# A change to a kernel

A Trainium2 kernel in Tile for eight cores. Each change is traced through the code before it is run; then its result is given, and at the end why.

## The inputs

From the reference program:

~~~python
D_MODEL = 1024
BATCH = 1
SEQ = 512
DEPTH = 1
D_CONV = 1024
CONV_K = 31
D_RNN = 1280
LRU_HEADS = 16
LRU_BLOCK = D_RNN // LRU_HEADS
LRU_CONV_K = 4
LRU_C = 8.0
D_FF = ((int(math.ceil(8 * D_MODEL / 3)) + 255) // 256) * 256
IN_SPLITS = (2 * D_CONV, D_RNN, D_RNN, D_MODEL, D_MODEL)
D_IN = sum(IN_SPLITS)
EPS = 1e-6
kernel_name = "hybrid_conformer_conv_rglru_gated_block"
_drawn_inputs = setup_float32
def setup_float32(seed: int = 0) -> dict:
    key = jax.random.key(0)
    ks = jax.random.split(key, 32)
    f32 = jnp.float32
    L = DEPTH
    def nrm(k, shape, fan_in, scale=1.0):
        return jax.random.normal(k, shape, f32) * (scale * fan_in ** -0.5)
    def small(k, shape, s=0.02):
        return jax.random.normal(k, shape, f32) * s
    x = jax.random.normal(ks[0], (BATCH, SEQ, D_MODEL), f32)
    a0 = jax.random.uniform(ks[16], (L, D_RNN), f32, 0.9, 0.999)
    lru_lambda = jnp.log(a0) - jnp.log1p(-a0)
    return {
        "x": x,
        "norm1_g": 1.0 + small(ks[1], (L, D_MODEL)),
        "w_in": nrm(ks[2], (L, D_MODEL, D_IN), D_MODEL),
        "b_in": small(ks[3], (L, D_IN)),
        "conv_dw_w": nrm(ks[4], (L, CONV_K, D_CONV), CONV_K),
        "conv_dw_b": small(ks[5], (L, D_CONV)),
        "conv_ln_g": 1.0 + small(ks[6], (L, D_CONV)),
        "conv_ln_b": small(ks[7], (L, D_CONV)),
        "conv_w_out": nrm(ks[8], (L, D_CONV, D_MODEL), D_CONV),
        "conv_b_out": small(ks[9], (L, D_MODEL)),
        "lru_conv_w": nrm(ks[10], (L, LRU_CONV_K, D_RNN), LRU_CONV_K),
        "lru_conv_b": small(ks[11], (L, D_RNN)),
        "lru_wa": nrm(ks[12], (L, LRU_HEADS, LRU_BLOCK, LRU_BLOCK), LRU_BLOCK),
        "lru_ba": small(ks[13], (L, D_RNN)),
        "lru_wx": nrm(ks[14], (L, LRU_HEADS, LRU_BLOCK, LRU_BLOCK), LRU_BLOCK),
        "lru_bx": small(ks[15], (L, D_RNN)),
        "lru_lambda": lru_lambda,
        "lru_w_out": nrm(ks[17], (L, D_RNN, D_MODEL), D_RNN),
        "w_mix_out": nrm(ks[18], (L, D_MODEL, D_MODEL), D_MODEL),
        "norm2_g": 1.0 + small(ks[19], (L, D_MODEL)),
        "ffn_w1": nrm(ks[20], (L, D_MODEL, D_FF), D_MODEL),
        "ffn_w3": nrm(ks[21], (L, D_MODEL, D_FF), D_MODEL),
        "ffn_w2": nrm(ks[22], (L, D_FF, D_MODEL), D_FF),
        "norm_f_g": 1.0 + small(ks[23], (D_MODEL,)),
    }
def setup_float32(seed=0):
    import zlib
    import numpy as np
    out = dict(_drawn_inputs(seed))
    spreads = {}
    factors = {'norm1_g': 5.179,
     'b_in': 2.971,
     'conv_dw_b': 16.362,
     'conv_ln_g': 40.078,
     'conv_ln_b': 42.212,
     'conv_b_out': 30.379,
     'lru_conv_b': 11.073,
     'lru_ba': 41.321,
     'lru_bx': 35.742,
     'norm2_g': 16.303,
     'norm_f_g': 24.489}
    for name, (base, spread) in spreads.items():
        noise = np.random.default_rng([zlib.crc32(name.encode()), seed]).standard_normal(out[name].shape)
        drawn = base * np.exp(spread * noise) if base else spread * noise
        out[name] = __import__('jax').numpy.asarray(drawn.astype(out[name].dtype))
    for name, factor in factors.items():
        out[name] = (out[name] * factor).astype(out[name].dtype)
    return out
def setup_inputs():
    return {k: jnp.asarray(v).astype(jnp.bfloat16) for k, v in setup_float32(0).items()}
~~~

## The kernel

This version passes the check below. Lines that stand in the diff are not repeated here, as marked.

~~~python
from concourse import bass, mybir
# ... lines 2 to 7 stand in the diff
GROUPS = [list(range(8))]
EPS = 1e-6
def input_shard_spec():
    return {
        "conv_dw_w": (None, None, EIGHT),
        "conv_dw_b": (None, EIGHT),
        "lru_conv_w": (None, None, EIGHT),
        "lru_conv_b": (None, EIGHT),
        "lru_wa": (None, EIGHT, None, None),
        "lru_wx": (None, EIGHT, None, None),
        "lru_ba": (None, EIGHT),
        "lru_bx": (None, EIGHT),
        "lru_lambda": (None, EIGHT),
        "ffn_w1": (None, None, EIGHT),
        "ffn_w3": (None, None, EIGHT),
        "ffn_w2": (None, EIGHT, None),
    }
def bc(ap, dim, n):
    a = ap.unsqueeze(dim)
    shape = list(a.shape)
    shape[dim] = n
    return a.broadcast_to(shape)
def kernel(tc, ins, outs):
    nc = tc.nc
    out = outs[0]
    from contextlib import ExitStack
# ... lines 34 to 40 stand in the diff
                     xc="x0", xg="hT0", xn="hT1", un="hT2", ma="hT3", mb="hT4", squ="hT5", sqx="hT6", x2r="hT7",
# ... lines 42 to 48 stand in the diff
            return PS.tile(list(shape), dt, name="ps", tag="ps")
        def mm(o, l, r, start, stop, **kw):
            nc.tensor.matmul(o, lhsT=l, rhs=r, start=start, stop=stop, skip_group_check=True, **kw)
        rcv_g = sb([128, 8, 2, 64], BF, "rcv_g")
        rcv_h = [sb([80, 8, 64], BF, f"rcv_h{h}") for h in range(2)]
        rcv_u = sb([128, 8, 64], BF, "rcv_u")
        rcv_x = [sb([128, 8, 2, 64], BF, f"rcv_x{i}") for i in range(4)]
        rcv_r = sb([128, 8, 64], F32, "rcv_r")
        NP = ((0, 256), (256, 128), (384, 128))
        rcv_f = [sb([128, 8, n], BF, f"rcv_f{i}") for i, (o, n) in enumerate(NP)]
        rcv_o = [sb([128, 8, 256], BF, f"rcv_o{i}") for i in range(2)]
        shared = [rcv_g, *rcv_h, rcv_u, *rcv_x, rcv_r, *rcv_f, *rcv_o]
        cc = es.enter_context(
            tc.collective(replica_groups=GROUPS, shared_outs=[t[:] for t in shared], sems=len(shared))
        )
        nsem = [0]
        def a2a(dst, src):
            s = cc.sems[nsem[0]]
            nsem[0] += 1
            inc = cc.remote_dma_broadcast_einops(dst, src, remote_sem=s, rearrange="R p S f -> S p R f")
            cc.wait_inc(s, inc, acquire=[dst])
        def ag(dst, src):
            s = cc.sems[nsem[0]]
            nsem[0] += 1
            inc = cc.remote_dma_broadcast_einops(dst, src, remote_sem=s, repeat="R p f -> S p R f")
            cc.wait_inc(s, inc, acquire=[dst])
        r1 = sb([8, 128], BF, "r1")
# ... lines 76 to 88 stand in the diff
        nc.gpsimd.memset(U[:, :, 0:32], 0.0)
# ... lines 90 to 113 stand in the diff
            n = 8 // pieces
            for i in range(pieces):
                nc.sync.dma_start(out=t[:, i * n:(i + 1) * n, :],
                                  in_=w_in[:, i * n:(i + 1) * n, bass.ds(pid * per + off, per)])
# ... lines 118 to 125 stand in the diff
        lw = sb([80, 16, 1024], BF, "lw")
        lwv = ins["lru_w_out"][0].rearrange("(r h p) c -> p h r c", p=80, h=2)
# ... lines 128 to 166 stand in the diff
            c = sb([w, n], F32, name)
            nc.vector.tensor_copy(out=c[:], in_=t[:])
            return c
        ss = [sb([128, 1], F32, f"ss{i}") for i in range(4)]
# ... lines 171 to 214 stand in the diff
        t1 = sb([80, 2], F32, "t1")
        t2 = sb([80, 2], F32, "t2")
        lam = cB[:, 4:6]
# ... lines 218 to 229 stand in the diff
            for k in range(4):
# ... lines 231 to 279 stand in the diff
            for j in range(4):
# ... lines 281 to 293 stand in the diff
        for h in range(2):
            nc.vector.tensor_tensor(out=IX[h][:], in0=IX[h][:], in1=V[h][:], op=ALU.mult)
# ... lines 296 to 308 stand in the diff
            gel = sb([80, 512], BF, f"gel{h}")
            nc.scalar.activation(out=gel[:], in_=trg[h][:80, :], func=AF.Gelu_apprx_tanh, bias=cA[:, 2 + h:3 + h])
# ... lines 311 to 343 stand in the diff
        nc.vector.tensor_tensor(out=xc[:], in0=rcv_u[:], in1=bc(mu[:], 1, 8), op=ALU.subtract)
        var = sb([128, 64], F32, "var")
        nc.vector.tensor_tensor(out=mu[:], in0=mu[:], in1=mu[:], op=ALU.mult)
        nc.vector.scalar_tensor_tensor(out=var[:], in0=ps_sq[:, 0:64], scalar=1.0 / 1024, in1=mu[:], op0=ALU.mult,
# ... lines 348 to 353 stand in the diff
        rv = sb([128, 64], F32, "rv")
        nc.vector.reciprocal(out=rv[:], in_=var[:])
        xn = sb([128, 8, 64], BF, "xn")
        un = sb([128, 8, 64], BF, "un")
        for q in range(2):
            k4 = slice(4 * q, 4 * q + 4)
            nc.vector.tensor_tensor(out=xn[:, k4, :], in0=xg[:, k4, :], in1=bc(rv[:], 1, 4), op=ALU.mult)
# ... lines 361 to 366 stand in the diff
        mb = sb([128, 8, 64], BF, "mb")
        nc.vector.tensor_tensor(out=mb[:], in0=v3(ps_b), in1=gate[:, 8:16, :], op=ALU.mult)
        ps_a = ps()
        for c in range(8):
            mm(ps_a[:, c * 64:(c + 1) * 64], bout[:, c * 128:(c + 1) * 128], ones[0:1, 0:64], c == 0, False)
        for q in range(2):
            for k in range(4 * q, 4 * q + 4):
                for c in range(8):
                    mm(ps_a[:, c * 64:(c + 1) * 64], cw[:, k, c * 128:(c + 1) * 128], un[:, k, :], False, k == 7)
        ma = sb([128, 8, 64], BF, "ma")
        for q in range(2):
# ... lines 378 to 397 stand in the diff
            mm(ps_v[:, 0:64], ones[:], sqx[:, r, :], r == 0, r == 7)
        rstd = sb([128, 64], F32, "rstd")
# ... lines 400 to 417 stand in the diff
                ffn_up(fi, (2 * i, 2 * i + 1))
        fT = []
        for fi, (o, n) in enumerate(FT):
            ffn_up(fi, (6, 7))
            s1 = sb([n, 512], F32, f"s1_{fi}")
            s3 = sb([n, 512], BF, f"s3_{fi}")
            f = sb([n, 512], BF, f"fT{fi}")
            nc.vector.tensor_tensor(out=s1[:], in0=up[fi][0][:n, :], in1=rB_[:n, :], op=ALU.mult)
            sl = sb([n, 512], BF, f"sl_{fi}")
            nc.scalar.activation(out=sl[:], in_=s1[:], func=AF.Silu)
            nc.vector.tensor_tensor(out=s3[:], in0=up[fi][1][:n, :], in1=rB_[:n, :], op=ALU.mult)
# ... lines 429 to 439 stand in the diff
            tn = [ps() for _ in range(8 // per)]
            for fi in range(3):
                for s in range(8):
                    for h in range(2):
                        mm(tn[s // per][64 * h:64 * (h + 1), (s % per) * cn:(s % per + 1) * cn],
                           fT[fi][:, s * 64:(s + 1) * 64], w2[fi][:, h * 512 + co:h * 512 + co + cn],
                           fi == 0 and s % per == 0, fi == 2, tile_position=(0, 64 * h))
            for j, t in enumerate(tn):
                o = sf[:, per * j:per * j + per, :]
                i_ = t[:].rearrange("p (b c) -> p b c", b=per)
                if j % 2 == 0:
                    nc.scalar.copy(out=o, in_=i_)
                else:
                    nc.vector.tensor_copy(out=o, in_=i_)
            a2a(rcv_f[nn][:], sf[:])
        ps_p = ps()
        jo = sb([128, 512], BF, "jo")
# ... lines 457 to 464 stand in the diff
        nc.scalar.activation(out=ro[:], in_=ps_p[:, 0:1], func=AF.Sqrt, scale=1.0 / 1024, bias=epst[:])
        nc.vector.reciprocal(out=ro[:], in_=ro[:])
        snd_o = sb([128, 512], BF, "snd_o")
# ... lines 468 to 475 stand in the diff
                eng.dma_start(out=ov[:, :, h * 512 + q * 256:h * 512 + q * 256 + 256],
                              in_=rcv_o[q][64 * h:64 * (h + 1), :, :])
~~~

## The check

Each version is built for the chip and then run in the instruction-level simulator with its race detector on. The run must end, and the outputs must be finite and agree with the reference within bounds. A version can fail by a data race, a semaphore race, a deadlock, NaN or inf, wrong values, a read of memory that it has not written, or a refusal by the build. The simulator fills memory that was never written with NaN and refuses most reads of bytes that still belong to an earlier tile. Tile gives a tile its slot at its first write; tiles of one tag take their slots in the order in which the code first writes them, while other ready work may be reordered; a deadlock over slots is found when the kernel is built.

## Change 1, to the kernel above

~~~diff
--- before.py
+++ after.py
@@ -2,6 +2,7 @@
 from concourse.masks import make_identity
 AF = mybir.ActivationFunctionType
 ALU = mybir.AluOpType
+E = mybir.EngineType
 BF = mybir.dt.bfloat16
 F32 = mybir.dt.float32
 EIGHT = ("core_a", "core_b", "hbm")
@@ -34,7 +35,7 @@
     with ExitStack() as es:
         es.enter_context(nc.allow_low_precision("bf16 activations"))
         es.enter_context(nc.allow_non_contiguous_dma("weight slices"))
-        es.enter_context(tc.manual_schedule(engines={mybir.EngineType.PE, mybir.EngineType.Activation}))
+        es.enter_context(tc.manual_schedule(engines={E.PE, E.Activation, E.DVE, E.Pool}))
         P = es.enter_context(tc.sbuf_pool(name="sb", bufs=1))
         PS = es.enter_context(tc.psum_pool(name="ps", bufs=8))
         reuse = dict(hs="junk0", gel0="junk1", gel1="thg", snd_h0="s8a", snd_h1="s8b",
@@ -42,7 +43,7 @@
                      s1_0="x0", s1_1="x1", s1_2="x2", s3_0="hT0", s3_1="hT1", s3_2="hT2", sl_0="hT3", sl_1="hT4",
                      sl_2="s8a", fT0="a_sb", fT1="u2", fT2="s8b", snd_f0="T0", snd_f1="T1", snd_f2="A0",
                      jo="hT5", snd_o="hT1", th00="x0", th01="x1", th10="x2", th11="x3", tha="y0",
-                     snd_g="y1")
+                     snd_g="y1", mw2="U", mw6="junk0", w1_0="w_gab")
         def sb(shape, dt, name):
             return P.tile(shape, dt, name=name, tag=reuse.get(name, name))
         def ps(shape=(128, 512), dt=F32):
@@ -76,13 +77,20 @@
         nc.scalar.dma_start(out=r1[:], in_=ins["norm1_g"][0].rearrange("(k p) -> k p", p=128))
         rA = sb([14, 80], BF, "rA")
         rB = sb([6, 80], BF, "rB")
-        nc.scalar.dma_start(out=rA[4:12, :], in_=ins["lru_conv_w"][0].rearrange("k (h p) -> (k h) p", p=80))
-        nc.scalar.dma_start(out=rA[12:14, :], in_=ins["lru_conv_b"][0].rearrange("(h p) -> h p", p=80))
         rC = sb([34, 128], BF, "rC")
         rD = sb([26, 128], BF, "rD")
         x_sb = [sb([128, 1024], BF, f"x{i}") for i in range(4)]
         for i in range(4):
             nc.sync.dma_start(out=x_sb[i][:], in_=ins["x"][0, i * 128:(i + 1) * 128, :])
+        nc.sync.dma_start(out=rA[4:12, :], in_=ins["lru_conv_w"][0].rearrange("k (h p) -> (k h) p", p=80))
+        nc.sync.dma_start(out=rA[12:14, :], in_=ins["lru_conv_b"][0].rearrange("(h p) -> h p", p=80))
+        pid = nc.sync.partition_id()
+        b_in = ins["b_in"]
+        for j, c in ((0, 2048), (2, 3328)):
+            nc.sync.dma_start(out=rA[j:j + 2, :],
+                              in_=b_in[0, bass.ds(pid * 160 + c, 160)].rearrange("(h p) -> h p", p=80))
+        epst = sb([128, 1], F32, "epst")
+        nc.gpsimd.memset(epst[:], EPS)
         ident = sb([128, 128], BF, "ident")
         make_identity(nc, ident[:])
         U = sb([128, 4, 540], BF, "U")
@@ -90,24 +98,15 @@
         zp = [sb([80, 515], BF, f"zp{h}") for h in range(2)]
         for h in range(2):
             nc.gpsimd.memset(zp[h][:, 0:3], 0.0)
-        pg = nc.gpsimd.partition_id()
-        b_in = ins["b_in"]
-        for j, c in ((0, 2048), (2, 3328)):
-            nc.gpsimd.dma_start(out=rA[j:j + 2, :],
-                                in_=b_in[0, bass.ds(pg * 160 + c, 160)].rearrange("(h p) -> h p", p=80))
+        W4 = sb([128, 4, 8], F32, "W4")
+        nc.gpsimd.memset(W4[:], 0.0)
         for o, n in ((4, "lru_lambda"), (0, "lru_ba"), (2, "lru_bx")):
             nc.gpsimd.dma_start(out=rB[o:o + 2, :], in_=ins[n][0].rearrange("(h p) -> h p", p=80))
+        nc.gpsimd.dma_start(out=rC[0:31, :], in_=ins["conv_dw_w"][0])
+        nc.gpsimd.dma_start(out=rC[31:32, :], in_=ins["conv_dw_b"][:, :])
         wab = [sb([80, 2, 80], BF, n) for n in ("lwa", "lwx")]
         for t, n in zip(wab, ("lru_wa", "lru_wx")):
             nc.gpsimd.dma_start(out=t[:], in_=ins[n][0].rearrange("h i j -> i h j"))
-        nc.gpsimd.dma_start(out=rC[0:31, :], in_=ins["conv_dw_w"][0])
-        nc.gpsimd.dma_start(out=rC[31:32, :], in_=ins["conv_dw_b"][:, :])
-        for j, c in ((32, 0), (33, 1024)):
-            nc.gpsimd.dma_start(out=rC[j:j + 1, :], in_=b_in[:, bass.ds(pg * 128 + c, 128)])
-        nc.gpsimd.dma_start(out=rD[0:2, :], in_=b_in[0, bass.ds(pg * 256 + 4608, 256)].rearrange("(b p) -> b p", p=128))
-        for o, n in ((2, "conv_ln_g"), (10, "conv_ln_b"), (18, "norm2_g")):
-            nc.gpsimd.dma_start(out=rD[o:o + 8, :], in_=ins[n][0].rearrange("(k p) -> k p", p=128))
-        pid = nc.sync.partition_id()
         w_in = ins["w_in"][0].rearrange("(k p) c -> p k c", p=128)
         def win(off, per, name, pieces):
             t = sb([128, 8, per], BF, name)
@@ -118,8 +117,11 @@
             return t
         w_rx = win(2048, 160, "w_rx", 2)
         w_a = win(0, 128, "w_a", 2)
+        for j, c in ((32, 0), (33, 1024)):
+            nc.sync.dma_start(out=rC[j:j + 1, :], in_=b_in[:, bass.ds(pid * 128 + c, 128)])
         w_g = win(1024, 128, "w_g", 2)
         w_rg = win(3328, 160, "w_rg", 2)
+        nc.sync.dma_start(out=rD[0:2, :], in_=b_in[0, bass.ds(pid * 256 + 4608, 256)].rearrange("(b p) -> b p", p=128))
         w_gab = win(4608, 256, "w_gab", 2)
         x_own = sb([64, 1024], BF, "x_own")
         nc.sync.dma_start(out=x_own[:], in_=ins["x"][0, bass.ds(pid * 64, 64), :])
@@ -128,39 +130,33 @@
         for h in range(2):
             for i in range(2):
                 nc.sync.dma_start(out=lw[:, h * 8 + i * 4:h * 8 + i * 4 + 4, :], in_=lwv[:, h, i * 4:(i + 1) * 4, :])
+        bout = sb([1, 1024], BF, "bout")
+        nc.sync.dma_start(out=bout[:], in_=ins["conv_b_out"][:, :])
         cw = sb([128, 8, 1024], BF, "cw")
         cwv = ins["conv_w_out"][0].rearrange("(k p) c -> p k c", p=128)
-        mw = sb([128, 8, 1024], BF, "mw")
+        for i in range(4):
+            nc.sync.dma_start(out=cw[:, i * 2:(i + 1) * 2, :], in_=cwv[:, i * 2:(i + 1) * 2, :])
         mwv = ins["w_mix_out"][0].rearrange("(k p) c -> p k c", p=128)
-        for t, v in ((cw, cwv), (mw, mwv)):
-            for i in range(4):
-                nc.sync.dma_start(out=t[:, i * 2:(i + 1) * 2, :], in_=v[:, i * 2:(i + 1) * 2, :])
-        bout = sb([1, 1024], BF, "bout")
-        nc.sync.dma_start(out=bout[:], in_=ins["conv_b_out"][:, :])
-        w1 = sb([128, 8, 352], BF, "w1")
-        w3 = sb([128, 8, 352], BF, "w3")
-        for i in range(2):
-            for t, n in ((w1, "ffn_w1"), (w3, "ffn_w3")):
-                v = ins[n][0].rearrange("(k p) c -> p k c", p=128)
-                nc.sync.dma_start(out=t[:, i * 4:(i + 1) * 4, :], in_=v[:, i * 4:(i + 1) * 4, :])
-        FT = ((0, 128), (128, 128), (256, 96))
-        w2 = [sb([n, 1024], BF, f"w2_{i}") for i, (o, n) in enumerate(FT)]
-        for t, (o, n) in zip(w2, FT):
-            nc.sync.dma_start(out=t[:], in_=ins["ffn_w2"][0, o:o + n, :])
-        gF = sb([128, 512], BF, "gF")
-        for h in range(2):
-            nc.sync.dma_start(
-                out=gF[h * 64:(h + 1) * 64, :],
-                in_=bc(ins["norm_f_g"][h * 512:(h + 1) * 512], 0, 64),
-            )
-        epst = sb([128, 1], F32, "epst")
-        nc.vector.memset(epst[:], EPS)
+        mwk = [None] * 8
+        def load_mix(k, n):
+            t = sb([128, n, 1024], BF, f"mw{k}")
+            nc.sync.dma_start(out=t[:], in_=mwv[:, k:k + n, :])
+            for i in range(n):
+                mwk[k + i] = t[:, i, :]
+        load_mix(0, 1)
+        load_mix(1, 1)
         warm = sb([128, 1], F32, "warm")
         nc.scalar.activation(out=warm[:], in_=epst[:], func=AF.Sqrt)
         ones = sb([128, 128], BF, "ones")
         nc.vector.memset(ones[:], 1.0)
         pairs = sb([128, 128], F32, "pairs")
         sdel = sb([128, 32], BF, "sdel")
+        nc.vector.tensor_tensor(out=sdel[:], in0=ident[:, 0:32], in1=ident[:, 32:64], op=ALU.add)
+        for j in (2, 3):
+            nc.vector.tensor_tensor(out=sdel[:], in0=sdel[:], in1=ident[:, j * 32:(j + 1) * 32], op=ALU.add)
+        for a in range(2):
+            nc.vector.tensor_tensor(out=pairs[:, a * 64:(a + 1) * 64], in0=ident[:, 0:64], in1=ident[:, 64:128],
+                                    op=ALU.add)
         def turn(rows, n, w, name):
             t = ps((w, n), BF)
             nc.tensor.transpose(t[:], rows[:], ident[:n, :n])
@@ -171,44 +167,73 @@
         rs = [sb([128, 1], F32, f"rs{i}") for i in range(4)]
         dg = [sb([128, 128], BF, f"dg{i}") for i in range(4)]
         junk = [sb([128, 1024], BF, f"junk{i}") for i in range(2)]
-        nc.scalar.activation(out=junk[0][:], in_=x_sb[0][:], func=AF.Square, accum_out=ss[0][:])
-        nc.vector.scalar_tensor_tensor(out=junk[1][:], in0=x_sb[1][:], scalar=1.0, in1=x_sb[1][:],
-                                       op0=ALU.mult, op1=ALU.mult, accum_out=ss[1][:])
-        nc.scalar.activation(out=junk[0][:], in_=x_sb[2][:], func=AF.Square, accum_out=ss[2][:])
-        nc.vector.scalar_tensor_tensor(out=junk[1][:], in0=x_sb[3][:], scalar=1.0, in1=x_sb[3][:],
-                                       op0=ALU.mult, op1=ALU.mult, accum_out=ss[3][:])
-        g1 = turn(r1, 8, 128, "g1")
-        for i in range(4):
+        def sq_act(i):
+            nc.scalar.activation(out=junk[0][:], in_=x_sb[i][:], func=AF.Square, accum_out=ss[i][:])
+        def sq_dve(i):
+            nc.vector.scalar_tensor_tensor(out=junk[1][:], in0=x_sb[i][:], scalar=1.0, in1=x_sb[i][:],
+                                           op0=ALU.mult, op1=ALU.mult, accum_out=ss[i][:])
+        def rsq(i):
             nc.scalar.activation(out=ss[i][:], in_=ss[i][:], func=AF.Sqrt, scale=1.0 / 1024, bias=epst[:])
             nc.vector.reciprocal(out=rs[i][:], in_=ss[i][:])
             nc.vector.tensor_scalar(out=dg[i][:], in0=ident[:], scalar1=rs[i][:], scalar2=None, op0=ALU.mult)
         hT = [sb([128, 512], BF, f"hT{k}") for k in range(8)]
+        def turn_x(half):
+            tk = [ps() for _ in range(8)]
+            for i in range(2):
+                for k in range(8):
+                    mm(tk[k][:, i * 128:(i + 1) * 128], x_sb[half * 2 + i][:, k * 128:(k + 1) * 128],
+                       dg[half * 2 + i][:], i == 0, True)
+            return tk
+        def evac_x(half, tk):
+            for k in range(8):
+                o = hT[k][:, half * 256:half * 256 + 256]
+                if k % 2 == 0:
+                    nc.scalar.activation(out=o, in_=tk[k][:, 0:256], func=AF.Copy, scale=g1[:, k:k + 1])
+                else:
+                    nc.vector.tensor_scalar(out=o, in0=tk[k][:, 0:256], scalar1=g1[:, k:k + 1], scalar2=None,
+                                            op0=ALU.mult)
+        def proj(w, c0, m, t=None, ks=range(8), ts=slice(0, 512)):
+            t = ps() if t is None else t
+            for k in ks:
+                mm(t[:m, 0:ts.stop - ts.start], w[:, k, c0:c0 + m], hT[k][:, ts], k == 0, k == 7)
+            return t
+        sq_act(0)
+        sq_dve(1)
+        rsq(0)
+        rsq(1)
+        sq_act(2)
+        g1 = turn(r1, 8, 128, "g1")
         cA = turn(rA, 14, 80, "cA")
-        for kk in range(2):
-            tk = [ps() for _ in range(4)]
-            for i in range(4):
-                for k in range(4):
-                    mm(tk[k][:, i * 128:(i + 1) * 128], x_sb[i][:, (kk * 4 + k) * 128:(kk * 4 + k + 1) * 128],
-                       dg[i][:], i == 0, True)
-            for k in range(4):
-                kx = kk * 4 + k
-                if k % 2 == 0:
-                    nc.scalar.activation(out=hT[kx][:], in_=tk[k][:], func=AF.Copy, scale=g1[:, kx:kx + 1])
-                else:
-                    nc.vector.tensor_scalar(out=hT[kx][:], in0=tk[k][:], scalar1=g1[:, kx:kx + 1], scalar2=None,
-                                            op0=ALU.mult)
+        tkA = turn_x(0)
+        sq_dve(3)
+        rsq(2)
+        rsq(3)
+        evac_x(0, tkA)
         d4 = sb([80, 8, 80], BF, "d4")
         nc.gpsimd.tensor_tensor(out=d4[:], in0=bc(ident[:80, :80], 1, 8), in1=bc(cA[:, 4:12], 2, 80), op=ALU.mult)
-        def proj(w, c0, m):
-            t = ps()
-            for k in range(8):
-                mm(t[:m, :], w[:, k, c0:c0 + m], hT[k][:], k == 0, k == 7)
-            return t
-        trx = [ps(), ps()]
+        for o, n in ((2, "conv_ln_g"), (10, "conv_ln_b"), (18, "norm2_g")):
+            nc.gpsimd.dma_start(out=rD[o:o + 8, :], in_=ins[n][0].rearrange("(k p) -> k p", p=128))
+        half = (slice(0, 256), slice(256, 512))
+        trx = [[ps(), ps()], None]
+        for k in range(4):
+            for h in range(2):
+                proj(w_rx, h * 80, 80, trx[0][h], (k,), half[0])
+        tkB = turn_x(1)
+        evac_x(1, tkB)
+        for k in range(4, 8):
+            for h in range(2):
+                proj(w_rx, h * 80, 80, trx[0][h], (k,), half[0])
+        trx[1] = [ps(), ps()]
         for k in range(8):
             for h in range(2):
-                mm(trx[h][:80, :], w_rx[:, k, h * 80:h * 80 + 80], hT[k][:], k == 0, k == 7)
+                proj(w_rx, h * 80, 80, trx[1][h], (k,), half[1])
+        for q in range(2):
+            nc.scalar.activation(out=zp[0][:, 3 + q * 256:259 + q * 256], in_=trx[q][0][:80, 0:256], func=AF.Identity,
+                                 bias=cA[:, 0:1])
+            nc.vector.tensor_scalar(out=zp[1][:, 3 + q * 256:259 + q * 256], in0=trx[q][1][:80, 0:256],
+                                    scalar1=cA[:, 1:2], scalar2=None, op0=ALU.add)
         cB = turn(rB, 6, 80, "cB")
+        ta = proj(w_a, 0, 128, None, range(0, 3))
         hb = sb([80, 4], F32, "hb")
         nc.vector.tensor_scalar(out=hb[:], in0=cB[:, 0:4], scalar1=0.5, scalar2=None, op0=ALU.mult)
         sp4 = sb([80, 2], F32, "sp4")
@@ -218,12 +243,8 @@
         nc.vector.tensor_scalar(out=t1[:], in0=lam, scalar1=-1.0, scalar2=None, op0=ALU.mult)
         nc.vector.tensor_tensor(out=t1[:], in0=t1[:], in1=lam, op=ALU.min)
         nc.vector.tensor_scalar(out=t2[:], in0=lam, scalar1=-1.0, scalar2=0.0, op0=ALU.mult, op1=ALU.max)
-        nc.scalar.activation(out=zp[0][:, 3:515], in_=trx[0][:80, :], func=AF.Identity, bias=cA[:, 0:1])
-        nc.vector.tensor_scalar(out=zp[1][:, 3:515], in0=trx[1][:80, :], scalar1=cA[:, 1:2], scalar2=None, op0=ALU.add)
         nc.scalar.activation(out=t1[:], in_=t1[:], func=AF.Exp)
         nc.scalar.activation(out=t1[:], in_=t1[:], func=AF.Ln, bias=1.0)
-        nc.vector.tensor_tensor(out=sp4[:], in0=t1[:], in1=t2[:], op=ALU.add)
-        nc.vector.tensor_scalar(out=sp4[:], in0=sp4[:], scalar1=4.0, scalar2=None, op0=ALU.mult)
         xb = [sb([80, 512], BF, f"xb{h}") for h in range(2)]
         for h in range(2):
             t = ps()
@@ -231,49 +252,64 @@
                 mm(t[:80, :], d4[:, 2 * k + h, :], zp[h][:, k:k + 512], k == 0, k == 3)
             nc.vector.tensor_scalar(out=xb[h][:], in0=t[:80, :], scalar1=cA[:, 12 + h:13 + h], scalar2=None,
                                     op0=ALU.add)
-        ta = proj(w_a, 0, 128)
-        th = [[sb([80, 512], F32, f"th{h}{gi}") for gi in range(2)] for h in range(2)]
-        y = [sb([80, 512], F32, f"y{h}") for h in range(2)]
-        T = [sb([80, 512], F32, f"T{h}") for h in range(2)]
-        A = [sb([80, 512], F32, f"A{h}") for h in range(2)]
-        A2 = [sb([80, 512], F32, f"A2{h}") for h in range(2)]
-        for h in range(2):
-            for gi in range(2):
-                t = ps()
-                mm(t[:80, :], wab[gi][:, h, :], xb[h][:], True, True)
-                nc.scalar.activation(out=th[h][gi][:], in_=t[:80, :], func=AF.Tanh, scale=0.5,
-                                     bias=hb[:, 2 * gi + h:2 * gi + h + 1])
-            nc.vector.tensor_scalar(out=y[h][:], in0=th[h][0][:], scalar1=1.0, scalar2=sp4[:, h:h + 1], op0=ALU.add,
-                                    op1=ALU.mult)
-            nc.scalar.activation(out=T[h][:], in_=y[h][:], func=AF.Tanh)
-            nc.scalar.activation(out=A2[h][:], in_=y[h][:], func=AF.Exp, scale=-2.0)
-            nc.scalar.activation(out=A[h][:], in_=y[h][:], func=AF.Exp, scale=-1.0)
+        nc.vector.tensor_tensor(out=sp4[:], in0=t1[:], in1=t2[:], op=ALU.add)
+        nc.vector.tensor_scalar(out=sp4[:], in0=sp4[:], scalar1=4.0, scalar2=None, op0=ALU.mult)
         cC = turn(rC, 34, 128, "cC")
-        a_sb = sb([128, 512], BF, "a_sb")
-        nc.vector.tensor_scalar(out=a_sb[:], in0=ta[:], scalar1=cC[:, 32:33], scalar2=None, op0=ALU.add)
-        hbg = sb([128, 1], F32, "hbg")
-        nc.vector.tensor_scalar(out=hbg[:], in0=cC[:, 33:34], scalar1=0.5, scalar2=None, op0=ALU.mult)
-        tg = proj(w_g, 0, 128)
-        thg = sb([128, 512], BF, "thg")
-        nc.scalar.activation(out=thg[:], in_=tg[:], func=AF.Tanh, scale=0.5, bias=hbg[:])
-        W4 = sb([128, 4, 8], F32, "W4")
-        nc.gpsimd.memset(W4[:], 0.0)
         for g in range(4):
             for j in range(4):
                 n = 8 if j < 3 else 7
                 src = cC[32 * g:32 * (g + 1), (2 - j) % 4:31:4]
                 nc.gpsimd.tensor_scalar(out=W4[32 * j:32 * (j + 1), g, 8 - n:8], in0=src[:, 0:n],
                                         scalar1=0.5, scalar2=None, op0=ALU.mult)
-        nc.vector.tensor_tensor(out=sdel[:], in0=ident[:, 0:32], in1=ident[:, 32:64], op=ALU.add)
-        for j in (2, 3):
-            nc.vector.tensor_tensor(out=sdel[:], in0=sdel[:], in1=ident[:, j * 32:(j + 1) * 32], op=ALU.add)
         cL = sb([128, 4, 8, 32], BF, "cL")
-        nc.vector.tensor_tensor(
+        nc.gpsimd.tensor_tensor(
             out=cL[:].rearrange("p g i c -> p (g i) c"),
             in0=bc(sdel[:], 1, 32),
             in1=bc(W4[:].rearrange("p g i -> p (g i)"), 2, 32),
             op=ALU.mult,
         )
+        hbg = sb([128, 1], F32, "hbg")
+        nc.vector.tensor_scalar(out=hbg[:], in0=cC[:, 33:34], scalar1=0.5, scalar2=None, op0=ALU.mult)
+        th = [[sb([80, 512], F32, f"th{h}{gi}") for gi in range(2)] for h in range(2)]
+        y = [sb([80, 512], F32, f"y{h}") for h in range(2)]
+        T = [sb([80, 512], F32, f"T{h}") for h in range(2)]
+        A = [sb([80, 512], F32, f"A{h}") for h in range(2)]
+        A2 = [sb([80, 512], F32, f"A2{h}") for h in range(2)]
+        V = T
+        IX = [th[h][1] for h in range(2)]
+        def gates(h):
+            for gi in range(2):
+                t = ps()
+                mm(t[:80, :], wab[gi][:, h, :], xb[h][:], True, True)
+                nc.scalar.activation(out=th[h][gi][:], in_=t[:80, :], func=AF.Tanh, scale=0.5,
+                                     bias=hb[:, 2 * gi + h:2 * gi + h + 1])
+        def decay(h):
+            nc.scalar.activation(out=T[h][:], in_=y[h][:], func=AF.Tanh)
+            nc.scalar.activation(out=A2[h][:], in_=y[h][:], func=AF.Exp, scale=-2.0)
+            nc.scalar.activation(out=A[h][:], in_=y[h][:], func=AF.Exp, scale=-1.0)
+        def y_of(h):
+            nc.vector.tensor_scalar(out=y[h][:], in0=th[h][0][:], scalar1=1.0, scalar2=sp4[:, h:h + 1], op0=ALU.add,
+                                    op1=ALU.mult)
+        def ix_of(h):
+            nc.vector.scalar_tensor_tensor(out=IX[h][:], in0=th[h][1][:], scalar=1.0, in1=xb[h][:], op0=ALU.add,
+                                           op1=ALU.mult)
+        def v_of(h):
+            nc.vector.scalar_tensor_tensor(out=V[h][:], in0=A2[h][:], scalar=1.0, in1=T[h][:], op0=ALU.add,
+                                           op1=ALU.mult)
+        gates(0)
+        y_of(0)
+        proj(w_a, 0, 128, ta, range(3, 8))
+        decay(0)
+        gates(1)
+        y_of(1)
+        ix_of(0)
+        a_sb = sb([128, 512], BF, "a_sb")
+        nc.vector.tensor_scalar(out=a_sb[:], in0=ta[:], scalar1=cC[:, 32:33], scalar2=None, op0=ALU.add)
+        tg = proj(w_g, 0, 128)
+        thg = sb([128, 512], BF, "thg")
+        nc.scalar.activation(out=thg[:], in_=tg[:], func=AF.Tanh, scale=0.5, bias=hbg[:])
+        decay(1)
+        v_of(0)
         u2 = sb([128, 512], BF, "u2")
         nc.vector.scalar_tensor_tensor(out=u2[:], in0=thg[:], scalar=1.0, in1=a_sb[:], op0=ALU.add, op1=ALU.mult)
         for g in range(4):
@@ -281,13 +317,8 @@
                 o = U[32 * j:32 * (j + 1), g, 28 + j:540]
                 i_ = u2[32 * g:32 * (g + 1), 0:512 - j]
                 (nc.gpsimd if j == 3 else nc.vector).tensor_copy(out=o, in_=i_)
-        V = T
-        IX = [th[h][1] for h in range(2)]
-        for h in range(2):
-            nc.vector.scalar_tensor_tensor(out=V[h][:], in0=A2[h][:], scalar=1.0, in1=T[h][:], op0=ALU.add,
-                                           op1=ALU.mult)
-            nc.vector.scalar_tensor_tensor(out=IX[h][:], in0=th[h][1][:], scalar=1.0, in1=xb[h][:], op0=ALU.add,
-                                           op1=ALU.mult)
+        ix_of(1)
+        v_of(1)
         for h in range(2):
             nc.scalar.activation(out=V[h][:], in_=V[h][:], func=AF.Sqrt, scale=0.25)
         hs = sb([80, 2, 512], BF, "hs")
@@ -296,13 +327,17 @@
             nc.vector.tensor_tensor_scan(out=hs[:, h, :], data0=A[h][:], data1=IX[h][:], initial=0.0,
                                          op0=ALU.mult, op1=ALU.add)
         trg = [proj(w_rg, 0, 80)]
+        cD = turn(rD, 26, 128, "cD")
+        hbd = sb([128, 2], F32, "hbd")
+        nc.vector.tensor_scalar(out=hbd[:], in0=cD[:, 0:2], scalar1=0.5, scalar2=None, op0=ALU.mult)
         tcv = ps()
         for i in range(8):
             for g in range(4):
                 mm(tcv[32 * g:32 * (g + 1), :], cL[:, g, i, :], U[:, g, 4 * i:4 * i + 512], i == 0, i == 7,
                    tile_position=(0, 32 * g))
+        load_mix(2, 2)
         snd_u = sb([128, 512], BF, "snd_u")
-        nc.vector.tensor_scalar(out=snd_u[:], in0=tcv[:], scalar1=cC[:, 31:32], scalar2=None, op0=ALU.add)
+        nc.scalar.activation(out=snd_u[:], in_=tcv[:], func=AF.Identity, bias=cC[:, 31:32])
         a2a(rcv_u[:], snd_u[:].rearrange("p (s t) -> p s t", s=8))
         trg.append(proj(w_rg, 80, 80))
         for h in range(2):
@@ -311,33 +346,32 @@
             snd_h = sb([80, 512], BF, f"snd_h{h}")
             nc.vector.tensor_tensor(out=snd_h[:], in0=hs[:, h, :], in1=gel[:], op=ALU.mult)
             a2a(rcv_h[h][:], snd_h[:].rearrange("p (s t) -> p s t", s=8))
-        cD = turn(rD, 26, 128, "cD")
-        hbd = sb([128, 2], F32, "hbd")
-        nc.vector.tensor_scalar(out=hbd[:], in0=cD[:, 0:2], scalar1=0.5, scalar2=None, op0=ALU.mult)
+        load_mix(4, 2)
+        load_mix(6, 2)
         snd_g = sb([128, 8, 2, 64], BF, "snd_g")
         tha = sb([128, 2, 512], BF, "tha")
-        for gi in range(2):
+        def gate_out(gi):
             t = proj(w_gab, gi * 128, 128)
             nc.scalar.activation(out=tha[:, gi, :], in_=t[:], func=AF.Tanh, scale=0.5, bias=hbd[:, gi:gi + 1])
             nc.vector.tensor_scalar(out=snd_g[:, :, gi, :], in0=tha[:, gi, :].rearrange("p (s t) -> p s t", s=8),
                                     scalar1=0.5, scalar2=0.5, op0=ALU.mult, op1=ALU.add)
+        gate_out(0)
         f2 = lambda t: t[:].rearrange("p s h t -> p s (h t)")
-        a2a(f2(rcv_g), f2(snd_g))
         gate = rcv_g[:].rearrange("p r b t -> p (r b) t")
         squ = sb([128, 8, 64], BF, "squ")
         nc.scalar.activation(out=squ[:], in_=rcv_u[:], func=AF.Square)
         ps_mu = ps()
         for r in range(8):
             mm(ps_mu[:, 0:64], ones[:], rcv_u[:, r, :], r == 0, r == 7)
+        ps_sq = ps()
+        for r in range(8):
+            mm(ps_sq[:, 0:64], ones[:], squ[:, r, :], r == 0, r == 7)
         ps_b = ps()
         def lru_out(h):
             for r in range(8):
                 for c in range(8):
                     mm(ps_b[:, c * 64:(c + 1) * 64], lw[:, h * 8 + r, c * 128:(c + 1) * 128], rcv_h[h][:, r, :],
                        h == 0 and r == 0 and c == 0, h == 1 and r == 7)
-        ps_sq = ps()
-        for r in range(8):
-            mm(ps_sq[:, 0:64], ones[:], squ[:, r, :], r == 0, r == 7)
         mu = sb([128, 64], F32, "mu")
         nc.vector.tensor_scalar(out=mu[:], in0=ps_mu[:, 0:64], scalar1=1.0 / 1024, scalar2=None, op0=ALU.mult)
         xc = sb([128, 8, 64], BF, "xc")
@@ -348,6 +382,8 @@
                                        op1=ALU.subtract)
         nc.vector.tensor_scalar(out=var[:], in0=var[:], scalar1=0.0, scalar2=None, op0=ALU.max)
         nc.scalar.activation(out=var[:], in_=var[:], func=AF.Sqrt, bias=epst[:])
+        gate_out(1)
+        a2a(f2(rcv_g), f2(snd_g))
         nc.scalar.activation(out=warm[:], in_=epst[:], func=AF.Silu)
         xg = sb([128, 8, 64], BF, "xg")
         nc.vector.tensor_tensor(out=xg[:], in0=xc[:], in1=bc(cD[:, 2:10], 2, 64), op=ALU.mult)
@@ -361,6 +397,23 @@
             nc.vector.tensor_tensor(out=xn[:, k4, :], in0=xn[:, k4, :], in1=bc(cD[:, 10 + 4 * q:14 + 4 * q], 2, 64),
                                     op=ALU.add)
             nc.scalar.activation(out=un[:, k4, :], in_=xn[:, k4, :], func=AF.Silu)
+        FT = ((0, 128), (128, 128), (256, 96))
+        w1k, w3k = [], []
+        for i in range(2):
+            for lst, n, nm in ((w1k, "ffn_w1", "w1"), (w3k, "ffn_w3", "w3")):
+                v = ins[n][0].rearrange("(k p) c -> p k c", p=128)
+                t = sb([128, 4, 352], BF, f"{nm}_{i}")
+                nc.sync.dma_start(out=t[:], in_=v[:, i * 4:(i + 1) * 4, :])
+                lst += [t[:, k, :] for k in range(4)]
+        w2 = [sb([n, 1024], BF, f"w2_{i}") for i, (o, n) in enumerate(FT)]
+        for t, (o, n) in zip(w2, FT):
+            nc.sync.dma_start(out=t[:], in_=ins["ffn_w2"][0, o:o + n, :])
+        gF = sb([128, 512], BF, "gF")
+        for h in range(2):
+            nc.sync.dma_start(
+                out=gF[h * 64:(h + 1) * 64, :],
+                in_=bc(ins["norm_f_g"][h * 512:(h + 1) * 512], 0, 64),
+            )
         v3 = lambda t: t[:].rearrange("p (c t) -> p c t", c=8)
         lru_out(0)
         lru_out(1)
@@ -378,20 +431,21 @@
             k4 = slice(4 * q, 4 * q + 4)
             nc.vector.tensor_tensor(out=ma[:, k4, :], in0=v3(ps_a)[:, k4, :], in1=gate[:, k4, :], op=ALU.mult)
             nc.vector.tensor_tensor(out=ma[:, k4, :], in0=ma[:, k4, :], in1=mb[:, k4, :], op=ALU.add)
-        ps_x = ps()
+        ps_x = [ps() for _ in range(4)]
         for c in range(8):
-            mm(ps_x[:, c * 64:(c + 1) * 64], x_own[:, c * 128:(c + 1) * 128], ident[:64, :64], c == 0, False)
+            mm(ps_x[c // 2][:, c % 2 * 64:c % 2 * 64 + 64], x_own[:, c * 128:(c + 1) * 128], ident[:64, :64], c % 2 == 0,
+               False)
         snd_x = [sb([128, 2, 64], BF, f"snd_x{i}") for i in range(4)]
         sqx = sb([128, 8, 64], BF, "sqx")
         for i in range(4):
-            c2 = slice(2 * i, 2 * i + 2)
-            for c in (2 * i, 2 * i + 1):
+            for c in range(2):
                 for k in range(8):
-                    mm(ps_x[:, c * 64:(c + 1) * 64], mw[:, k, c * 128:(c + 1) * 128], ma[:, k, :], False, k == 7)
-            nc.vector.tensor_tensor(out=snd_x[i][:], in0=v3(ps_x)[:, c2, :], in1=bc(cD[:, 18 + 2 * i:20 + 2 * i], 2, 64),
-                                    op=ALU.mult)
+                    mm(ps_x[i][:, c * 64:(c + 1) * 64], mwk[k][:, (2 * i + c) * 128:(2 * i + c + 1) * 128], ma[:, k, :],
+                       False, k == 7)
+            xq = ps_x[i][:, 0:128].rearrange("p (c t) -> p c t", c=2)
+            nc.vector.tensor_tensor(out=snd_x[i][:], in0=xq, in1=bc(cD[:, 18 + 2 * i:20 + 2 * i], 2, 64), op=ALU.mult)
             ag(rcv_x[i][:].rearrange("p r c t -> p r (c t)"), snd_x[i][:].rearrange("p c t -> p (c t)"))
-            nc.scalar.activation(out=sqx[:, c2, :], in_=v3(ps_x)[:, c2, :], func=AF.Square)
+            nc.scalar.activation(out=sqx[:, 2 * i:2 * i + 2, :], in_=xq, func=AF.Square)
         x2r = sb([128, 8, 64], BF, "x2r")
         ps_v = ps()
         for r in range(8):
@@ -400,18 +454,16 @@
         nc.scalar.activation(out=rstd[:], in_=ps_v[:, 0:64], func=AF.Sqrt, scale=1.0 / 1024, bias=epst[:])
         nc.vector.reciprocal(out=rstd[:], in_=rstd[:])
         ag(rcv_r[:], rstd[:])
-        nc.scalar.copy(out=x2r[:], in_=v3(ps_x))
+        for i in range(4):
+            nc.scalar.copy(out=x2r[:, 2 * i:2 * i + 2, :], in_=ps_x[i][:, 0:128].rearrange("p (c t) -> p c t", c=2))
         nc.scalar.activation(out=warm[:], in_=epst[:], func=AF.Silu)
-        for a in range(2):
-            nc.gpsimd.tensor_tensor(out=pairs[:, a * 64:(a + 1) * 64], in0=ident[:, 0:64],
-                                    in1=ident[:, 64:128], op=ALU.add)
         rB_ = rcv_r[:].rearrange("p r t -> p (r t)")
         up = [[ps(), ps()] for _ in FT]
         def ffn_up(fi, cs):
             o, n = FT[fi]
-            for w, t in zip((w1, w3), up[fi]):
+            for w, t in zip((w1k, w3k), up[fi]):
                 for c in cs:
-                    mm(t[:n, :].rearrange("p (r t) -> p r t", r=8), w[:, c, o:o + n], rcv_x[c // 2][:, :, c % 2, :],
+                    mm(t[:n, :].rearrange("p (r t) -> p r t", r=8), w[c][:, o:o + n], rcv_x[c // 2][:, :, c % 2, :],
                        c == 0, c == 7)
         for i in range(3):
             for fi in range(3):
@@ -429,11 +481,12 @@
             nc.vector.tensor_tensor(out=f[:], in0=sl[:], in1=s3[:], op=ALU.mult)
             fT.append(f)
         nc.scalar.activation(out=warm[:], in_=epst[:], func=AF.Sqrt)
-        ps_o = ps()
-        for h in range(2):
-            for q in range(4):
-                mm(ps_o[64 * h:64 * (h + 1), q * 128:(q + 1) * 128], x2r[:, 4 * h + q, :], ident[:], q == 0, False,
-                   tile_position=(0, 64 * h))
+        ps_o = [ps() for _ in NP]
+        for (co, cn), t in zip(NP, ps_o):
+            for h in range(2):
+                for q in range(co // 128, (co + cn) // 128):
+                    mm(t[64 * h:64 * (h + 1), q * 128 - co:q * 128 - co + 128], x2r[:, 4 * h + q, :], ident[:],
+                       q * 128 == co, False, tile_position=(0, 64 * h))
         for nn, (co, cn) in enumerate(NP):
             sf = sb([128, 8, cn], BF, f"snd_f{nn}")
             per = 512 // cn
@@ -457,8 +510,8 @@
         so = [sb([128, 1], F32, f"so{i}") for i in range(len(NP))]
         for nn, (co, cn) in enumerate(NP):
             for r in range(8):
-                mm(ps_o[:, co:co + cn], ident[:], rcv_f[nn][:, r, :], False, r == 7)
-            nc.scalar.activation(out=jo[:, co:co + cn], in_=ps_o[:, co:co + cn], func=AF.Square, accum_out=so[nn][:])
+                mm(ps_o[nn][:, 0:cn], ident[:], rcv_f[nn][:, r, :], False, r == 7)
+            nc.scalar.activation(out=jo[:, co:co + cn], in_=ps_o[nn][:, 0:cn], func=AF.Square, accum_out=so[nn][:])
         for nn in range(len(NP)):
             mm(ps_p[:, 0:1], pairs[:], so[nn][:], nn == 0, nn == len(NP) - 1)
         ro = sb([128, 1], F32, "ro")
@@ -468,8 +521,10 @@
         ov = out[0].rearrange("(r t) c -> t r c", t=64)
         for q in range(2):
             cs = slice(q * 256, q * 256 + 256)
-            nc.vector.scalar_tensor_tensor(out=snd_o[:, cs], in0=ps_o[:, cs], scalar=ro[:], in1=gF[:, cs],
-                                           op0=ALU.mult, op1=ALU.mult)
+            for (co, cn), t in zip(NP, ps_o):
+                if q * 256 <= co < q * 256 + 256:
+                    nc.vector.scalar_tensor_tensor(out=snd_o[:, co:co + cn], in0=t[:, 0:cn], scalar=ro[:],
+                                                   in1=gF[:, co:co + cn], op0=ALU.mult, op1=ALU.mult)
             ag(rcv_o[q][:], snd_o[:, cs])
             for h in range(2):
                 eng = nc.sync if h == 0 else nc.scalar
~~~

### Trace

1. Hunks in order.
- `E` alias; `manual_schedule` gains DVE and Pool beside PE and Activation. Tag map gains `mw2="U"`, `mw6="junk0"`, `w1_0="w_gab"`.
- rA rows and the `b_in` slices move to sync with `pid`; `epst` is now a Pool memset; the `W4` memset moves up; rC and rD loads move.
- `mw`, `w1`, `w3` are split into pieces; `w2` and `gF` load later; `sdel` and `pairs` are built early on DVE.
- Norm and transpose are split into halves: `turn_x`, `evac_x`, `proj` with `t`, `ks`, `ts`; `trx` becomes two pairs of PSUM tiles.
- `cL` moves to Pool; gates and decay become functions; `ta` is begun early and finished later.
- `snd_u` evacuates on ACT; `cD` moves earlier; `gate_out(1)` and the gate a2a move down.
- `ps_x` becomes four tiles; `ps_o` becomes three.

2. rA: who writes rows 0 to 13 before `turn(rA, 14, 80, "cA")`? Rows 4:12 and 12:14 come from sync, and rows 0:2 and 2:4 from the loop `((0, 2048), (2, 3328))`. All 14 are covered. rC has 0:31, 31, 32 and 33, which is 34 rows. rD has 0:2, 2:10, 10:18 and 18:26. Every row is written before its turn in the code.

3. New tags. U is 4*540*2 = 4320 bytes per partition and mw2 is 2*1024*2 = 4096, so it fits; `load_mix(2, 2)` stands after the `tcv` matmuls, the last readers of U. junk0 is 2048 bytes and mw6 is 4096, so that tag grows by 2048; hs, its previous holder, is last read by the `snd_h` products, ahead of `load_mix(6, 2)`. w1_0 is 4*352*2 = 2816 against w_gab's 4096, and `gate_out(1)`, the last w_gab reader, precedes it in code. Total SBUF shrinks: mw took 16384 bytes, while its new own space is 2048 + 2048 + 4096 + 2048.

4. Pool operands: `cL` reads `sdel` and `W4`, both SBUF; the W4 `tensor_scalar` reads cC, which `turn` copies into SBUF. The Trainium skill's PSUM page says GpSimd cannot touch PSUM; none of these does. `pairs` and `sdel` read `ident` after `make_identity`. These are legal.

5. PSUM slots. The pool is `psum_pool(name="ps", bufs=8)` and every tile has `tag="ps"`. One [128, 512] F32 tile is 2048 bytes per partition, one bank, so 8 slots fill all 8 banks. Since PE is under `manual_schedule`, its instructions keep program order. A slot comes at a tile's first write and is freed after its last accessor.

6. First trips. `turn(r1...)` and `turn(rA...)` take two slots, released by DVE copies standing after `sq_dve(1)`, `rsq(0)` and `rsq(1)`. `turn_x(0)` then needs eight: `tk[0]`..`tk[5]` take the six left, while `tk[6]` and `tk[7]` reuse g1's and cA's slots. Do those copies depend on any tkA result? They read only their transposes, and the DVE work ahead of them reads `x_sb`, `ss` and `ident`. So `turn_x(0)` proceeds with all eight slots held by tkA.

7. `evac_x(0, tkA)` frees tkA one by one, even k by ACT, odd k by DVE. Ahead of these in the queues are `sq_dve(3)`, `rsq(2)` and `rsq(3)`, fed by x and `ss`; nothing there waits on PE. All eight slots become free.

8. Next on PE is `trx = [[ps(), ps()], None]` with
`for k in range(4): for h in range(2): proj(w_rx, h * 80, 80, trx[0][h], (k,), half[0])`.
The matmul `k=0, h=0` first-writes `trx[0][0]`, and `k=0, h=1` first-writes `trx[0][1]`. Two slots are held and six are free. Their reads of `hT[k][:, 0:256]` were produced by step 7.

9. When is `trx[0]` released? Its remaining writers are `for k in range(4, 8)` after `evac_x(1, tkB)`, and its readers are the `zp` evacuations `trx[q][0][:80, 0:256]`, later still. Both come after `turn_x(1)` in code, so neither tile can be freed during it.

10. `turn_x(1)`: `tk = [ps() for _ in range(8)]`, then `for i in range(2): for k in range(8): mm(tk[k][:, i * 128:(i + 1) * 128], ...)`. At i=0, k=0..5 take the six free slots: 2 + 6 = 8 held. At i=0, k=6, `tk[6]` needs a ninth slot.

11. Can any of the eight be freed first? tkB[0] has another writer, the i=1, k=0 matmul, which PE reaches only after i=0, k=6 and k=7. Its reader `evac_x(1, tkB)` reads `tk[k][:, 0:256]`, including those i=1 columns. tkB[1]..[5] are in the same position. `trx[0][0]` and `trx[0][1]` need PE matmuls standing after all of `turn_x(1)`. Every release therefore lies behind the blocked instruction in PE's fixed order.

12. Might the tiles share a slot or be fewer? `ps()` always calls `PS.tile` anew, and `proj` given `t` writes that `trx` tile and makes no new one. The peak need is 2 + 8 = 10 banks against 8. Nor may tkB claim slots before trx[0]: tiles of one tag are first written in code order. The earlier code's pattern took four `tk` tiles at a time and made `trx` only afterwards, so this pressure is new.

13. Remaining places, briefly. Later peak: three `ps_o` plus up to four `tn` tiles for the second and third pieces (512 // 128 = 4, and 8 // 4 = 2 tiles; for cn = 256, per = 2 gives 4) is at most seven. The `up` stage uses six, with `ps_x` already copied to `x2r`. The `ps_x` start flags clear one own bank each with `c % 2 == 0`. These hold no fault met earlier.

14. Weighing: the slot cycle at `turn_x(1)`, i=0, k=6 is fixed by counts and program order on every schedule, and it precedes any data fault, since slots are assigned when the kernel is built. The forecast is a deadlock over PSUM slots found by the build.

Verdict before the run: it deadlocks (chance of passing: 3 in 100).

### Result

The version deadlocked.

~~~text
concourse.bass_interp.DeadlockException: Deadlock detected!
Tile ps_309 (needed by I-317, InstMatmult from kernel.py::52) is waiting for a slot of tag 'ps' (without tag= or offset=, a tile's tag is its name) of pool 'ps' (bufs=8); all of that tag's slots are held by ps_293, ps_294, ps_303, ps_304, ps_305, ps_306, ps_307, ps_308.
Tile mw2_550 (needed by I-551, InstDMACopy from kernel.py::143) is waiting for a slot of tag 'U' of pool 'sb' (bufs=1); all of that tag's slots are held by U_146.
Tile w1_0_650 (needed by I-651, InstDMACopy from kernel.py::406) is waiting for a slot of tag 'w_gab' of pool 'sb' (bufs=1); all of that tag's slots are held by w_gab_178.
If the tiles on a line above must be live at the same time, raise bufs= for their tag or give some of them another tag.
Core 0, ins I-318, InstMatmult from kernel.py::52 deadlocked waiting for instruction I-317, InstMatmult from kernel.py::52 to start in instruction I-318
Core 0, ins I-319, InstMatmult from kernel.py::52 deadlocked waiting for instruction I-318, InstMatmult from kernel.py::52 to start in instruction I-319
~~~

## Trying a fix

Steps 10 and 11 found it: `ps_309`, needed by I-317, is `tk[6]`; `ps_293` and `ps_294` are `trx[0]`, `ps_303` to `ps_308` are tkB[0] to [5]. `turn_x` must use fewer banks. Separately, `squ` in `hT5` would wait for the moved `gate_out(1)`, behind its `ps_sq` readers.

~~~diff
--- before.py
+++ after.py
@@ -40,5 +40,5 @@
         PS = es.enter_context(tc.psum_pool(name="ps", bufs=8))
         reuse = dict(hs="junk0", gel0="junk1", gel1="thg", snd_h0="s8a", snd_h1="s8b",
-                     xc="x0", xg="hT0", xn="hT1", un="hT2", ma="hT3", mb="hT4", squ="hT5", sqx="hT6", x2r="hT7",
+                     xc="x0", xg="hT0", xn="hT1", un="hT2", ma="hT3", mb="hT4", squ="x3", sqx="hT6", x2r="hT7",
                      s1_0="x0", s1_1="x1", s1_2="x2", s3_0="hT0", s3_1="hT1", s3_2="hT2", sl_0="hT3", sl_1="hT4",
                      sl_2="s8a", fT0="a_sb", fT1="u2", fT2="s8b", snd_f0="T0", snd_f1="T1", snd_f2="A0",
@@ -179,17 +179,19 @@
         hT = [sb([128, 512], BF, f"hT{k}") for k in range(8)]
         def turn_x(half):
-            tk = [ps() for _ in range(8)]
+            tk = [ps() for _ in range(4)]
             for i in range(2):
                 for k in range(8):
-                    mm(tk[k][:, i * 128:(i + 1) * 128], x_sb[half * 2 + i][:, k * 128:(k + 1) * 128],
-                       dg[half * 2 + i][:], i == 0, True)
+                    c0 = k % 2 * 256 + i * 128
+                    mm(tk[k // 2][:, c0:c0 + 128], x_sb[half * 2 + i][:, k * 128:(k + 1) * 128],
+                       dg[half * 2 + i][:], i == 0 and k % 2 == 0, True)
             return tk
         def evac_x(half, tk):
             for k in range(8):
                 o = hT[k][:, half * 256:half * 256 + 256]
+                i_ = tk[k // 2][:, k % 2 * 256:k % 2 * 256 + 256]
                 if k % 2 == 0:
-                    nc.scalar.activation(out=o, in_=tk[k][:, 0:256], func=AF.Copy, scale=g1[:, k:k + 1])
+                    nc.scalar.activation(out=o, in_=i_, func=AF.Copy, scale=g1[:, k:k + 1])
                 else:
-                    nc.vector.tensor_scalar(out=o, in0=tk[k][:, 0:256], scalar1=g1[:, k:k + 1], scalar2=None,
+                    nc.vector.tensor_scalar(out=o, in0=i_, scalar1=g1[:, k:k + 1], scalar2=None,
                                             op0=ALU.mult)
         def proj(w, c0, m, t=None, ks=range(8), ts=slice(0, 512)):
~~~

Each `turn_x` call now fills four full banks, so `trx[0]` plus tkB needs six slots, and `trx[1]` makes eight. One start per bank suffices because it clears the whole bank's `has_written` bits, so each later column range, written once without start, overwrites. `squ` needs 1024 bytes in `x3`, whose `th11` is last read by the scan, so it no longer waits for `hT[5]`. The `mw2` and `w1_0` waits should clear once PE advances. A later ordering cycle or a Pool race in the moved code remains possible. Chance of passing: 77 in 100.

The patched version passed the check.

The pass confirms that the two edits together suffice. It does not prove the `squ` hunk, which no run tested alone and no message named; the code's order supports it. The patch cures the slot fault and keeps the split halves. An even k evacuated on ACT and the odd k after it, evacuated on DVE, now share a bank, so Tile orders those reads. The patched version was not run on a chip.

## Why change 1 failed

The rule for the first fault comes from the trace's account of slots and from the message: tiles of one tag that are open together must fit in `bufs`. Before the change, four `tk` tiles at a time were written and read out, and `trx` was begun only afterwards.

The second fault follows the same rule in SBUF, where the pool has `bufs=1`: a tile cannot take over a tag if a last reader of the old tile stands, in a fixed engine order, behind a reader of the new one. `squ` took over `hT5`, while `gate_out(1)`, which reads `hT[5]`, was moved below the `ps_sq` matmuls that read `squ`. PE would wait for `squ`, and `squ` for PE. Earlier, both `w_gab` projections stood ahead of `squ`. The first run stopped too early to show this; it is recounted from the code.

On a chip. The build stops while the instructions are being ordered, so no program exists and nothing reaches a chip.

The trace in hindsight. Steps 9 to 12 decided the forecast, and they hold. The sum in step 3 holds too: its four terms are mw0, mw1, mw4 and the growth of junk0, 10240 bytes in all.

Step 3 checked the tags that the change added. The old entry `squ="hT5"` also needed a check, because the change moved a reader of `hT5` below it. The waits on U and `w_gab` in the message were consequences of the stall: the patched version keeps both entries and passed. It also keeps the lines whose later PSUM peaks step 13 counts, and ran to the end. Step 13 names the wrong piece, though: the four `tn` tiles belong to the first piece, and the second and third take two each, as its own parenthesis works out.

To carry over. When a change splits a PSUM accumulation around another group of tiles on an engine whose order is fixed, count the tiles still open plus the new ones against `bufs` at each first write. When it moves a reader down, check also which later tile reuses the tag of what it reads.
